# A change to a kernel

A Trainium2 kernel in raw Bass. Each change is traced through the code before it is run; then its result is given, and at the end why.

## The inputs

From the reference program:

~~~python
D_MODEL = 1024
BATCH = 1
SEQ = 256
DEPTH = 4
GRID_W = 64
CTX_LEN = 256
N_MIXERS = 3
N_RWKV = (DEPTH + 2) // 3
N_SSD = (DEPTH + 1) // 3
N_ATTN = DEPTH // 3
NORM_EPS = 1e-6
RW_HEAD = 64
RW_HEADS = D_MODEL // RW_HEAD
RW_DECAY_LORA = 64
RW_A_LORA = 64
RW_GATE_LORA = 128
RW_GN_EPS = 64e-5
SSD_INNER = 2 * D_MODEL
SSD_HEAD = 64
SSD_HEADS = SSD_INNER // SSD_HEAD
SSD_GROUPS = 8
SSD_STATE = 128
SSD_CONV = 3
SSD_CHUNK = 64
SSD_CONV_DIM = SSD_INNER + 2 * SSD_GROUPS * SSD_STATE
SSD_IN_DIM = SSD_INNER + SSD_CONV_DIM + 2 * SSD_HEADS
AT_HEADS = 16
AT_KV_HEADS = 4
AT_HEAD = 64
AT_WINDOW = 128
AT_BLOCK = 128
ROPE_BASE = 10000.0
FFN_DIM = 2816
FFN_CONV = 3
kernel_name = 'hybrid_rwkv_ssd_swa_flow_backbone'
~~~

The reference program's inputs, by name, type and shape:

~~~text
x: float32 [1, 256, 1024]
c: float32 [1, 1024]
ctx: float32 [1, 256, 1024]
c_ctx: float32 [1024]
ada_w: float32 [4, 1024, 6144]
ada_b: float32 [4, 6144]
norm1_g: float32 [4, 1024]
norm2_g: float32 [4, 1024]
ffn_w_in: float32 [4, 1024, 5632]
ffn_conv: float32 [4, 3, 5632]
ffn_w_out: float32 [4, 2816, 1024]
final_g: float32 [1024]
rw_mu: float32 [2, 6, 1024]
rw_wr: float32 [2, 1024, 1024]
rw_wk: float32 [2, 1024, 1024]
rw_wv: float32 [2, 1024, 1024]
rw_wo: float32 [2, 1024, 1024]
rw_w0: float32 [2, 2, 1024]
rw_w1: float32 [2, 2, 1024, 64]
rw_w2: float32 [2, 2, 64, 1024]
rw_a0: float32 [2, 2, 1024]
rw_a1: float32 [2, 2, 1024, 64]
rw_a2: float32 [2, 2, 64, 1024]
rw_g1: float32 [2, 1024, 128]
rw_g2: float32 [2, 128, 1024]
rw_kk: float32 [2, 1024]
rw_ka: float32 [2, 1024]
rw_rk: float32 [2, 16, 64]
rw_ln_g: float32 [2, 1024]
rw_ln_b: float32 [2, 1024]
ssd_w_in: float32 [1, 1024, 6208]
ssd_conv_w: float32 [1, 3, 4096]
ssd_conv_b: float32 [1, 4096]
ssd_dt_bias: float32 [1, 2, 32]
ssd_a_log: float32 [1, 2, 32]
ssd_d: float32 [1, 32]
ssd_norm_g: float32 [1, 2048]
ssd_w_out: float32 [1, 2048, 1024]
at_w_qkv: float32 [1, 1024, 1536]
at_w_o: float32 [1, 1024, 1024]
at_sink: float32 [1, 16]
~~~

## The kernel

This version passes the check below. Parts that the changes do not touch are left out, as marked.

~~~python
from contextlib import ExitStack, contextmanager
import math
import concourse.bass as bass
from concourse import mybir
P = 128
D = 1024
KD = D // P
CTX = 256
SEQ = 256
T = CTX + SEQ
SEG = 256
NCH = T // P
DEPTH = 4
F = 2816
NF = F // P
# ... lines 16 to 23 left out
Q = 64
NQ = T // Q
ORDER_Q = [[0, 1, 2, 3, 4, 5, 6, 7], [3, 2, 1, 0, 7, 6, 5, 4]]
LEVELS = (16, 32)
BLK = 16
BLOCK_STRIDE = 128 * (Q + 1)
# ... lines 30 to 43 left out
class Counts:
# ... lines 45 to 50 left out
        assert label is None or label not in self.marks, label
# ... lines 52 to 54 left out
    def at(self, label, i=None, back=0):
        if self.draft is None:
            return 1
        name, value, loop = self.draft.marks[label]
        if loop is None:
            return value
        step, trips = self.draft.loops[loop][name]
        if i is None:
            return value + (trips - 1) * step
        value -= back * step
        assert value >= 1, (label, value)
        return i * step + value
    def here(self, sem, i=None):
# ... lines 68 to 73 left out
        step, _ = self.draft.loops[self.loop_name][name]
# ... lines 75 to 86 left out
    def loop(self, eng, name, trips, start=0):
        before = dict(self.now)
# ... lines 89 to 92 left out
        for sem, v in list(self.now.items()):
            step = v - before.get(sem, 0)
            if step:
                self.loops.setdefault(name, {})[sem] = (step, trips)
                self.now[sem] = before.get(sem, 0) + trips * step
def getname(sem):
    return sem if isinstance(sem, str) else sem.name
def program(nc, a, out, draft, scratch, blocks_dram, layers=range(DEPTH), mixers=True, only=range(DEPTH)):
    C = Counts(draft)
    ctx = ExitStack()
    with ctx:
# ... lines 104 to 107 left out
        PS = ctx.enter_context(nc.psum_tensor("PS", [P, 8, 512], F32))
        X = sb("X", KD, T)
        H = sb("H", KD * T)
# ... lines 111 to 125 left out
        SEGS = (slice(0, SEG), slice(SEG, T))
# ... lines 127 to 134 left out
        act_done = sem("act_done")
        vec_done = sem("vec_done")
# ... lines 137 to 148 left out
        gram_stored = sem("gram_stored")
# ... lines 150 to 154 left out
        pe, act, vec, pool, sp = nc.tensor, nc.scalar, nc.vector, nc.gpsimd, nc.sync
# ... lines 156 to 165 left out
        def lag(ins, label=None):
            ins.then_inc(vec_done, C.mark(vec_done, label))
            vec.wait_ge(vec_done, C.here(vec_done) - 1 if C.draft is not None else 1)
# ... lines 169 to 184 left out
        def load_unit(i, label, *parts):
            slot = C.now.get("unit", 0) // 2 % 2
            slot_of[label] = slot
            for h in range(2):
# ... lines 189 to 191 left out
                for n, (dst, src) in enumerate(parts):
                    ks = slice(4 * h, min(4 * h + 4, src.shape[1]))
                    last = n == len(parts) - 1
                    sp.dma_start(dst(WR[:, slot])[:, ks], src[:, ks]).then_inc(
# ... lines 196 to 200 left out
        def use_unit(i, label, outs, rhs, nk, first, last, m=P, ready=None):
            slot = C.now.get("w_unit_pe", 0) % 2
            C.mark("w_unit_pe", None)
            for k in range(nk):
# ... lines 205 to 209 left out
                if k == 3:
                    mm.then_inc(w_used, C.mark(w_used, label + ".half" if i is None else None))
# ... lines 212 to 259 left out
        def start_sp():
            sp.dma_start(K[:, 0:2 * P], a["consts"][:, 0:2 * P]).then_inc(
                cond_loaded, C.mark(cond_loaded, None, 16))
            for n, name in enumerate(("c_ctx", "c")):
                src = a["c"][0] if n else a["c_ctx"]
                sp.dma_start(CONDITION[8 * n:8 * n + 8, :], flat1(src)).then_inc(
# ... lines 266 to 285 left out
        def start_pe():
# ... lines 287 to 306 left out
            def transposed(k):
# ... lines 308 to 311 left out
                mm.then_inc(pe_done, C.mark(pe_done, f"xt{k}"))
# ... lines 313 to 344 left out
        def start_act():
# ... lines 346 to 352 left out
            for k in range(KD):
                act.wait_ge(pe_done, C.at(f"xt{k}"))
# ... lines 355 to 368 left out
        def over_inputs(acc, src, label, i, n=KD):
# ... lines 370 to 415 left out
        def square(dst, x, lo, label=None, i=None):
            v(vec.tensor_tensor(dst[:, lo:T], x, x, ALU.mult), label, i)
        def add_squares(src, lo, label=None, i=None):
# ... lines 419 to 424 left out
        RIDES = {"r0": [(0, n) for n in range(4, 12)] + [(1, 0), (1, 1)], "f0": [(1, n) for n in range(2, 12)],
# ... lines 426 to 433 left out
        def ride_pool(at, j):
            l, n = RIDES[at][j]
            for h in range(2):
                if j:
                    pool.wait_ge(vec_done, C.at(f"{at}.half{h}.{j - 1}"))
# ... lines 439 to 505 left out
        def last_halves(tag, units, rhs, r_last):
# ... lines 507 to 510 left out
            for n in range(2):
                o = halves(tag)[n][0]
                for j, (m, r, nk) in enumerate(units):
# ... lines 514 to 525 left out
                    elif r == r_last:
                        mm.then_inc(pe_done, C.mark(pe_done, f"{tag}.half{m}"))
# ... lines 528 to 653 left out
        def mixing_norm_pool(l):
            for k in range(KD):
                pool.wait_ge(act_done, C.at(f"n1{l}.h{k}"))
# ... lines 657 to 688 left out
        G = BIG[:, 0:NF * T].rearrange("p (f t) -> p f t", f=NF)
        CV = WORK[:, 0:2048].rearrange("p (q h t) -> p q h t", q=2, h=2)
# ... lines 691 to 698 left out
        EV = [w.rearrange("p (n t) -> p n t", n=7) for w in (WORK[:, 10496:12288], WORK[:, 13824:15616])]
        EP1, EP2, EU2, EU3, EP4, EP5, EP3 = range(7)
        BA, BB, BC, BD = 0, 1, 2, 6
        PLAIN_BANKS = (4, 5)
# ... lines 703 to 705 left out
        NU_OUT = PAIRS * PARTS
# ... lines 707 to 814 left out
        def ffn_in_act(l):
# ... lines 816 to 825 left out
            def centre(f, h):
                if f:
                    act.wait_ge(vec_done, C.at(lab(f, ("c1", "c2")[h])))
                    src = EV[f % 2][:, EP1:EU2 + 1:2, :] if h == 0 else EV[f % 2][:, EP4:EP5 + 1, :]
                else:
                    act.wait_ge(pair_used(l, f), C.at(lab(f, f"plain{h}")))
                    src = halves_of(PS[:, PLAIN_BANKS[h], :])
# ... lines 833 to 852 left out
        def ffn_in_vec(l):
# ... lines 854 to 889 left out
            def neighbours(f):
# ... lines 891 to 893 left out
                for t in (0, 2):
                    for h in range(2):
                        if t == 0:
                            vec.wait_ge(act_done, C.at(lab(f, f"m{h}")))
                        dst = seg2(CV[:, f % 2, h, :], 0, 1 - t // 2, SEG - t // 2)
# ... lines 899 to 982 left out
        def ffn_pe(l, lo):
            more = l + 1 < DEPTH
# ... lines 985 to 1000 left out
        def ffn_out_pe(l):
# ... lines 1002 to 1005 left out
            late = [j for u, j in ends.items() if u > NU_OUT - 3]
# ... lines 1007 to 1017 left out
            def unit_of(f):
                r = (f - NF) % PARTS
                g11, g21 = (lambda k: G[:, 4 * r + k, SEGS[0]]), (lambda k: G[:, NF // 2 + 4 * r + k, SEGS[0]])
# ... lines 1021 to 1167 left out
        def taps(dst, src, w0, w2, lo, label=None, i=None):
# ... lines 1169 to 1190 left out
        def ffn_vec(l, lo):
            more = l + 1 < DEPTH
# ... lines 1193 to 1200 left out
            for m in range(KD - 1 if more else 0, KD):
# ... lines 1202 to 1204 left out
                if f"fo{l}" in halved_tail and m == KD - 1:
                    leave((vec_done,), f"ffn{l}.front")
                    side_ended(vec, f"ffn{l}")
                    vec.wait_ge(pe_done, C.at(f"fo{l}.half{m}"))
# ... lines 1209 to 1233 left out
        def part(tag, opened, rhs, m, r, bank, lo, k0, k1, last, nk=KD):
# ... lines 1235 to 1248 left out
        def parts_vec(tag, l, banks, r, lo, formed=None):
            v(vec.memset(SS, 0.0))
            v(vec.memset(SQB, 0.0))
            for m in range(KD):
# ... lines 1253 to 1255 left out
                if tag in halved_tail and m == KD - (1 if r else 2):
# ... lines 1257 to 1260 left out
                    for n in range(2):
                        for m in halved:
                            vec.wait_ge(*((w_used, C.at(f"{tag}.w{m}{r}.used")) if n else (pe_done, C.at(f"{tag}.half{m}"))))
# ... lines 1264 to 1331 left out
        def attn_pe(l, lo):
# ... lines 1333 to 1350 left out
            def values(m):
# ... lines 1352 to 1354 left out
                mm.then_inc(pe_done, C.mark(pe_done, f"vt{m}"))
# ... lines 1356 to 1442 left out
        def attn_act(l, lo):
# ... lines 1444 to 1447 left out
            def values(m):
                act.wait_ge(pe_done, C.at(f"vt{m}"))
# ... lines 1450 to 1554 left out
        GROUPS = 8
# ... lines 1556 to 1567 left out
        def ssd_pool(l):
# ... lines 1569 to 1572 left out
            pool.dma_start(DTB, a["ssd_dt_bias"][0].rearrange("d h -> (d h)").unsqueeze(1)).then_inc(
                side_loaded[1], C.mark(side_loaded[1], None, 16))
            pool.dma_start(ALOG, a["ssd_a_log"][0].rearrange("d h -> (d h)").unsqueeze(1)).then_inc(
# ... lines 1576 to 1624 left out
        def ssd_pe(l, lo):
            def gemm(n, q):
                if (n, q) >= (0, 4):
                    n0, q0 = (0, q - 4) if n == 0 else (n, q - 2) if q >= 2 else (n - 1, q + 4)
                    pe.wait_ge(*((vec_done, C.at(f"s{n0}.cv{q0}")) if q0 < 4 else (act_done, C.at(f"s{n0}.zs{q0 - 4}"))))
# ... lines 1630 to 1632 left out
            def transposes(n):
# ... lines 1634 to 1647 left out
                for c in range(NCH):
                    cs = slice(c * P, (c + 1) * P)
# ... lines 1650 to 1757 left out
        def ssd_act(l, lo):
# ... lines 1759 to 1784 left out
            def by_token(n):
                for q in range(2):
                    act.wait_ge(pe_done, C.at(f"s{n}.xt{q}"))
# ... lines 1788 to 1838 left out
            for n in range(GROUPS):
                more = n + 1 < GROUPS
# ... lines 1841 to 1865 left out
        def ssd_vec(l, lo):
            enter(vec, (vec_done,), f"n1{l}")
            Z, E, R, S, S2, Q_, DT, AC_ = DTw
# ... lines 1869 to 1888 left out
            for c in range(NCH):
                cs = slice(c * P, (c + 1) * P)
# ... lines 1891 to 1918 left out
            def steps(n):
# ... lines 1920 to 1968 left out
            for n in range(GROUPS):
                more = n + 1 < GROUPS
# ... lines 1971 to 1990 left out
                if more:
# ... lines 1992 to 1994 left out
                if more:
# ... lines 1996 to 2003 left out
        RKV = BIG[:, 0:12288].rearrange("p (n k t) -> p n k t", n=3, k=KD)
# ... lines 2005 to 2007 left out
        TH, AL, GS = WORK[:, 0:512], WORK[:, 512:1024], WORK[:, 1024:1536]
        W2A, A2A, G2A = WORK[:, 1536:2560], WORK[:, 2560:3584], WORK[:, 10240:11264]
        room = [[BIG, 12288, 20480], [WORK, 11264, 13312], [WORK, 3584, 10240], [WORK, 13312, WORK_N]]
        def work(n):
            for r in room:
                if r[1] + n <= r[2]:
                    r[1] += n
                    return r[0][:, r[1] - n:r[1]]
            raise AssertionError(n)
# ... lines 2017 to 2027 stand in the diff
        NS = [[NSALL[:, s_, d] for s_ in range(2)] for d in range(2)]
        ZB = [sub() for _ in range(2)]
        ZB32 = [z[:, 0:2, :].rearrange("p c (h f) -> p (c h) f", h=2) for z in ZB]
        YT, SQ, YN = (work(T) for _ in range(3))
        RSB = SQ
        WS, US, SP = ([work(Q) for _ in range(2)] for _ in range(3))
        STR = [[work(Q) for _ in range(2)] for _ in range(2)]
        assert room[3][1] <= WORK_N - 40
# ... lines 2036 to 2043 stand in the diff
        PLACE = {"r": 0, "k": 1, "v": 2}
        LORA = {"w": 2, "a": 3, "g": 4}
        LAST_UNIT = {name: f"{name}{KD - 1}" if name in PLACE else name for name, _ in PROJ}
        SLOTS = 2 * KD
        RW_BANKS = (3, 4, 5, 0, 1, 3, 4, 5)
        OUT_W = {2: AA.rearrange("p d (k c) -> p (d k) c", c=P), 3: PN.rearrange("p d (k c) -> p (d k) c", c=P)}
# ... lines 2050 to 2052 left out
        RIDE_STEPS = {0: ((6, 6, 6, 6), (8, 8, 8, 8), (4, 4, 4, 3, 3, 3, 3, 0)),
                      3: ((6, 6, 6, 6), (2, 2, 2, 2), (3, 3, 2, 3, 3, 2, 0, 0))}
        def tok(ch):
            return slice(ch * Q, ch * Q + Q)
        def slot_steps(h):
            i, s = h // 2, h % 2
# ... lines 2059 to 2069 stand in the diff
                    ("O", m, 6, 7) for m in range(3)] + [("P2e", i - 1), ("O", 3, 0, 4), ("P2v", i - 1), ("P3", i - 1),
                                                         ("O", 3, 4, 7)]
            both = (2 * i, 2 * i + 1)
# ... lines 2073 to 2098 stand in the diff
                if k < len(chain):
                    steps.append(chain[k])
                steps += [b[1:] for b in late if b[0] == k]
            if s == 0 and i:
# ... lines 2103 to 2110 stand in the diff
            return ap.rearrange("p (k n) -> p k n", n=n)
        def run(steps):
            for q in range(SLOTS + 1):
                for kind, *at in slot_steps(q):
                    if kind in steps:
                        steps[kind](*at)
        def stage_first(steps, u):
            for kind in STAGED[u]:
                if kind in steps:
                    steps[kind](0)
        def rwkv_sp(l):
            j, t = l // 3, f"r{l}"
            for name, _ in PROJ:
# ... lines 2124 to 2127 left out
                elif name == "g":
# ... lines 2129 to 2133 left out
                if name == "k":
                    enter(sp, (), f"n1{l}")
                    for dst, src in ((W2A, a["rw_w2"][j].rearrange("d r n -> (d r) n")),
                                     (A2A, a["rw_a2"][j].rearrange("d r n -> (d r) n")), (G2A, a["rw_g2"][j])):
                        sp.dma_start(dst, src).then_inc(
# ... lines 2139 to 2141 left out
            for i in range(KD):
                for s_ in range(2):
# ... lines 2144 to 2147 left out
                    for h, hs in enumerate(HALF):
                        dst = bass.AP(wide.tensor, 8 * s_ * BLOCK_STRIDE + h * (Q * Q + Q),
                                      [[Q, Q], [BLOCK_STRIDE, 8], [1, Q]])
                        sp.dma_start(dst, NSALL[hs, s_].rearrange("p d c f -> p (d c) f")).then_inc(
# ... lines 2152 to 2155 left out
                sp.dma_start(BTN[:, :].rearrange("p (i j) -> p i j", j=BLK),
                             bass.AP(wide.tensor, 0, [[BLK * (Q + 1), P], [Q, BLK], [1, BLK]])).then_inc(
# ... lines 2158 to 2164 left out
                sp.dma_start(XB.rearrange("p (x j) -> p x j", j=BLK),
                             narrow.rearrange("(x t j) -> t x j", x=16, j=BLK)).then_inc(
                    inverse_loaded, C.mark(inverse_loaded, f"{t}.t{i}.inverse", 16))
            sp.wait_ge(vec_done, C.at(f"{t}.t{KD - 1}.sd1"))
# ... lines 2169 to 2172 left out
        def rwkv_pe(l, lo):
            t = f"r{l}"
            def mm(o, lhs, rhs, start=True, stop=True):
                return pe.matmul(o, lhs, rhs, start=start, stop=stop)
            def done(ins, label):
                ins.then_inc(pe_done, C.mark(pe_done, f"{t}.{label}"))
            def low_rank(n, w, x, d, bank, label):
                ds = HALF[d]
# ... lines 2181 to 2188 stand in the diff
                pe.wait_ge(act_done, C.at(f"{t}.t{n}.s1"))
                low_rank(n, A2A, AL, 0, 6, f"t{n}.pa0")
                low_rank(n, A2A, AL, 1, 7, f"t{n}.pa1")
            def ks(n):
                pe.wait_ge(act_done, C.at(f"{t}.t{n}.a0"))
                done(mm(PS[:, 6, :], const("blk"), KK), f"t{n}.kks")
            def vt(n):
                pe.wait_ge(act_done, C.at(f"{t}.{2 * n - 1}.bk1") if n else C.at(f"{t}.t{n}.a1"))
                for ch in range(NQ):
                    for hs in HALF:
# ... lines 2199 to 2217 stand in the diff
                            out = bank[hs, 4 * Q + c * Q:4 * Q + c * Q + Q]
                            if d:
                                last = mm(out, AD[hs, d, cs], removed[hs, cs])
                            else:
                                last = mm(out, removed[hs, cs], AD[hs, d, cs])
                    done(last, f"{q}.gt{s}")
            def grams_r(i, s):
# ... lines 2225 to 2230 left out
                elif not lo and (i or s):
                    i0, s0 = (i, 0) if s else (i - 1, 1)
                    pe.wait_ge(vec_done, C.at(f"{t}.{i0}.g1r{s0}"))
                for d in range(2):
                    for c in range(4):
# ... lines 2236 to 2255 stand in the diff
                    cs = tok(ORDER_Q[d][4 * s + c])
                    for hs in HALF:
                        if lo and s == 0:
                            last = mm(PS[hs, 6, c * P:c * P + Q], SD[hs, d, cs], ar[hs, d, 0, cs])
                        else:
                            last = mm(PS[hs, 6, c * P:c * P + P], SD[hs, d, cs], ar[hs, d, :, cs])
# ... lines 2262 to 2268 stand in the diff
                done(last, f"{q}.hb{s}")
            def z_step(q, s, m):
                d, n = q % 2, LEVELS[m]
                if m == 0:
                    pe.wait_ge(act_done, C.at(f"{t}.{q}.n{s}"))
                    pe.wait_ge(vec_done, C.at(f"{t}.{q // 2}.xi{s}"))
# ... lines 2275 to 2281 stand in the diff
                        last = mm(PS[hs, 3 + d, o], NS[d][s][hs, c, :], y[hs, 32:64] if narrow else y[hs, :])
                done(last, f"{q}.z{s}{m}")
            def x_step(q, s, m):
# ... lines 2285 to 2291 stand in the diff
                for c in range(4):
# ... lines 2293 to 2303 stand in the diff
                ch = ORDER_Q[d][c]
                if c % 4 == 0:
                    pe.wait_ge(vec_done, C.at(f"{t}.{q}.xt{c // 4}{len(LEVELS) - 1}"))
                    pe.wait_ge(vec_done, C.at(f"{t}.{q}.g2{c // 4}"))
                    pe.wait_ge(act_done, C.at(f"{t}.t{i}.vt"))
                if c:
                    pe.wait_ge(vec_done, C.at(f"{t}.{q}.st{c - 1}"))
                elif i:
                    pe.wait_ge(vec_done, C.at(f"{t}.{q - 2}.us{NQ - 1}"))
                for hs in HALF:
                    last = mm(PS[hs, d, 0:Q], G2[hs, d, c, 0:Q], VTK[i % 2][hs, tok(ch)], stop=c == 0)
                if c:
                    for hs in HALF:
                        last = mm(PS[hs, d, 0:Q], AR[i % 2][hs, d, 0, tok(ch)], STR[d][c % 2][hs, :], start=False)
                done(last, f"{q}.w{c}")
            def chain_u(q, c):
# ... lines 2320 to 2326 stand in the diff
                ch = ORDER_Q[d][c]
                v_tok, y = VTK[i % 2], PS[:, 2, tok(ch)]
                if c % 4 == 0:
                    pe.wait_ge(act_done, C.at(f"{t}.{q}.bk{c // 4}"))
                pe.wait_ge(vec_done, C.at(f"{t}.{q}.us{c}"))
                if c < NQ - 1:
                    for hs in HALF:
                        mm(PS[hs, d, P:P + Q], BK[hs, d, c, Q:P], v_tok[hs, tok(ch)], stop=False)
                    for hs in HALF:
                        last = mm(PS[hs, d, P:P + Q], BK[hs, d, c, 0:Q], US[d][hs, :], start=False)
                    done(last, f"{q}.sp{c}")
# ... lines 2338 to 2342 left out
                for hs in HALF:
                    mm(y[hs, :], v_tok[hs, tok(ch)], G2[hs, d, c, Q:P], start=first, stop=False)
                for hs in HALF:
                    last = mm(y[hs, :], US[d][hs, :], G1R[hs, d, c, :], start=False, stop=False)
                if c:
                    for hs in HALF:
                        last = mm(y[hs, :], STR[d][c % 2][hs, :], AR[i % 2][hs, d, 1, tok(ch)], start=False,
# ... lines 2350 to 2360 stand in the diff
                pe.wait_ge(act_done, C.at(f"{t}.t{j}.sq"))
                done(mm(PS[:, 6, lo:T], const("blkmean"), SQ[:, lo:T]), f"t{j}.va")
            def post3(j):
                pe.wait_ge(act_done, C.at(f"{t}.t{j}.rs"))
                done(mm(PS[:, 6, lo:T], G2A[:, j * P:j * P + P], GS[:, lo:T]), f"t{j}.gate")
            opened = {}
            def output(m, k0, k1):
# ... lines 2368 to 2375 left out
                for k in range(k0, k1):
                    last = mm(PS[:, RW_BANKS[m], lo:T], OUT_W[m][:, k, :], RKV[:, 0, k, lo:T], k == 0, k == KD - 1)
                if k1 == KD:
                    done(last, f"out{m}")
# ... lines 2380 to 2382 left out
            staging = {"L01": l01, "L23": l23, "KS": ks, "VT": vt, "BV": bv, "GTA": first_grams}
            before_unit = [None, None]
            for n, (name, m) in enumerate(PROJ):
# ... lines 2386 to 2410 left out
            run({"L01": l01, "L23": l23, "KS": ks, "VT": vt, "BV": bv, "GT": grams, "R": grams_r,
                 "H": grams_k, "Z": z_step, "X": x_step, "W": chain_w, "U": chain_u, "S": chain_s, "P2": post2, "P3": post3,
# ... lines 2413 to 2424 left out
        def rwkv_act(l, lo):
            t, B = f"r{l}", B_RW + l // 3
            enter(act, (act_done,), f"n1{l}")
            def copy(dst, src, label):
                s(act.activation(dst, src, ACT.Copy), f"{t}.{label}")
            def kf(n):
                if n:
                    act.wait_ge(vec_done, C.at(f"{t}.t{n - 1}.ad1"))
                    act.wait_ge(pool_done, C.at(f"{t}.t{n - 1}.ar1"))
                s(act.activation(KF, RKV[:, 1, n, :], ACT.Copy, scale=columns(B, 48 + 32 + n, 1)))
                s(act.activation(KK, RKV[:, 1, n, :], ACT.Square, scale=columns(B, 48 + 32 + n, 1)), f"{t}.t{n}.kk2")
            def gate(n, which, d, bank):
                act.wait_ge(pe_done, C.at(f"{t}.t{n}.p{which}{d}"))
                s(act.activation((SIG, AA)[which == "a"][:, d, :], PS[:, bank, :], ACT.Sigmoid,
                                 bias=columns(B, 48 + 16 * (which == "a") + 8 * d + n, 1)),
# ... lines 2440 to 2446 stand in the diff
                gate(n, "a", 0, 6)
                gate(n, "a", 1, 7)
            def replacement(n, d):
                act.wait_ge(vec_done, C.at(f"{t}.ka"))
                if n:
                    act.wait_ge(pe_done, C.at(f"{t}.{2 * n - 2 + d}.hb1"))
                s(act.activation(SD[:, d, :], AA[:, d, :], ACT.Identity, scale=columns(B, 48 + 40 + n, 1),
                                 bias=KA1[:, n:n + 1]), f"{t}.t{n}.sdr{d}")
            def ks(n):
                act.wait_ge(pe_done, C.at(f"{t}.t{n}.kks"))
                s(act.activation(KK, PS[:, 6, :], ACT.Ln, bias=MC[:, 4:5]), f"{t}.t{n}.kkl")
            def kse(n):
                act_last()
                s(act.activation(KK, KK, ACT.Exp, scale=-0.5), f"{t}.t{n}.kkr")
            def pn(n, d):
                act.wait_ge(vec_done, C.at(f"{t}.t{n}.sums{d}"))
                s(act.activation(PN[:, d, :], ARS[:, d, 1, :], ACT.Exp, scale=LOG_W, bias=MC[:, 3:4]), f"{t}.t{n}.pn{d}")
            def pct(n):
                for d in range(2):
                    if n >= 2:
                        act.wait_ge(vec_done, C.at(f"{t}.{2 * n - 4 + d}.st{NQ - 2}"))
                    ends = ARS[:, d, 1, :].rearrange("p (c t) -> p c t", c=NQ)[:, :, (Q - 1, 0)[d]]
                    s(act.activation(PCT[n % 2][:, d, :], ends, ACT.Copy, scale=math.exp(-MID)), f"{t}.t{n}.pct{d}")
# ... lines 2470 to 2473 left out
            def vt(n):
                act.wait_ge(pe_done, C.at(f"{t}.t{n}.vtp"))
                if n >= 2:
                    act.wait_ge(pe_done, C.at(f"{t}.{2 * n - 3}.y{NQ - 1}"))
                copy(VTK[n % 2], PS[:, 7, :], f"t{n}.vt")
            def grams(i, s_):
                for d in range(2):
                    q = 2 * i + d
                    act.wait_ge(pe_done, C.at(f"{t}.{q}.gt{s_}"))
                    if i:
                        act.wait_ge(pe_done, C.at(f"{t}.{q - 2}.z{s_}{len(LEVELS) - 1}"))
# ... lines 2485 to 2505 left out
            def y_end(j):
                act.wait_ge(pe_done, C.at(f"{t}.{2 * j + 1}.y{NQ - 1}"))
# ... lines 2508 to 2526 left out
            for name, m in PROJ:
                cols = slice(lo if name in "rg" else 0, T)
                if name in LORA:
                    dst, func = {"w": (TH, ACT.Tanh), "a": (AL, ACT.Copy), "g": (GS, ACT.Sigmoid)}[name]
# ... lines 2531 to 2543 left out
        def rwkv_pool(l):
# ... lines 2545 to 2553 left out
            def rates(n, d):
                pool.wait_ge(act_done, C.at(f"{t}.t{n}.ax{d}"))
                pool.wait_ge(vec_done, C.at(f"{t}.t{n}.kkn"))
                if n >= 2:
                    pool.wait_ge(pe_done, C.at(f"{t}.{2 * n - 4 + d}.y{NQ - 1}"))
# ... lines 2559 to 2570 left out
            steps = {"ar0": lambda n: rates(n, 0), "ar1": lambda n: rates(n, 1)}
# ... lines 2572 to 2575 left out
        def rwkv_vec(l, lo):
# ... lines 2577 to 2586 left out
            steps, last, own = RIDE_STEPS[l], len(RIDES[t]) - 1, 3 if l else 6
# ... lines 2588 to 2631 left out
            def scan(n, d):
# ... lines 2633 to 2635 left out
                lag(vec.tensor_tensor_scan(ARS[:, d, 1, :], RESET, SIG[:, d, :], 0.0, ALU.mult, ALU.add))
            def sub0(n):
                vec_last()
                lag(vec.tensor_tensor(ARS[:, 0, 0, :], ARS[:, 0, 1, :], SIG[:, 0, :], ALU.subtract), f"{t}.t{n}.sums0")
            def sub1(n):
                vec_last()
                lag(vec.tensor_tensor(c8(ARS[:, 1, 0, :]), c8(ARS[:, 1, 1, :])[:, :, Q - 1:Q].broadcast_to([P, NQ, Q]),
                                    c8(ARS[:, 1, 1, :]), ALU.subtract))
            def sum1(n):
                vec_last()
                lag(vec.tensor_tensor(ARS[:, 1, 1, :], ARS[:, 1, 0, :], SIG[:, 1, :], ALU.add), f"{t}.t{n}.sums1")
            def pr0(n):
                vec.wait_ge(act_done, C.at(f"{t}.t{n}.kkr"))
                lag(vec.tensor_tensor(KK, KK, KF, ALU.mult), f"{t}.t{n}.kkn")
            def pr2(n, d):
                vec.wait_ge(act_done, C.at(f"{t}.t{n}.sdr{d}"))
                lag(vec.tensor_tensor(SD[:, d, :], SD[:, d, :], RKV[:, 1, n, :], ALU.mult))
            def bsum(n):
# ... lines 2654 to 2656 left out
                lag(vec.tensor_tensor(BS[:, lo:T], SD[:, 0, lo:T], SD[:, 1, lo:T], ALU.add))
            def bs(n):
                vec_last()
                lag(vec.scalar_tensor_tensor(BS[:, lo:T], BS[:, lo:T], col(6, n), RKV[:, 0, n, lo:T], ALU.mult, ALU.mult),
                  f"{t}.t{n}.bs")
            def bv(n):
                vec.wait_ge(pe_done, C.at(f"{t}.t{n}.bvp"))
# ... lines 2664 to 2691 stand in the diff
                vec.wait_ge(pe_done, C.at(f"{t}.{i}.gr{s_}"))
                keep = const("si0", 2).rearrange("p (d f) -> p d f", d=2)[:, :, Q:P].unsqueeze(2).broadcast_to([P, 2, 4, Q])
                lag(vec.tensor_tensor(G1R[:, :, 4 * s_:4 * s_ + 4, :], PS[:, 5, :].rearrange("p (d c f) -> p d c f", d=2, c=4),
                                    keep, ALU.mult), f"{t}.{i}.g1r{s_}")
            def grams_k(q, s_):
                d = q % 2
                vec.wait_ge(pe_done, C.at(f"{t}.{q}.h2{s_}"))
                cols = slice(0, Q if lo and s_ == 0 else P)
                lag(vec.tensor_tensor(G2[:, d, 4 * s_:4 * s_ + 4, cols], PS[:, 6, :].rearrange("p (c f) -> p c f", c=4)[:, :, cols],
# ... lines 2701 to 2715 stand in the diff
            def chain_s(q, c):
                i, d = q // 2, q % 2
                if c == NQ - 1:
                    return
                pct = lambda n: PCT[i % 2][:, d, ORDER_Q[d][n]:ORDER_Q[d][n] + 1]
                new = STR[d][(c + 1) % 2]
                vec.wait_ge(pe_done, C.at(f"{t}.{q}.sp{c}"))
                if c:
                    vec.wait_ge(act_done, C.at(f"{t}.{q}.pre{c}"))
                    lag(vec.scalar_tensor_tensor(new, PS[:, d, P:P + Q], pct(c), SP[d], ALU.mult, ALU.add),
                      f"{t}.{q}.st{c}")
                else:
                    vec.wait_ge(act_done, C.at(f"{t}.t{i}.pct{d}"))
                    lag(vec.tensor_scalar(new, PS[:, d, P:P + Q], pct(c), None, ALU.mult), f"{t}.{q}.st{c}")
# ... lines 2730 to 2739 left out
            staging = {"sc0": lambda n: scan(n, 0), "sub0": sub0, "sc1": lambda n: scan(n, 1), "sub1": sub1, "sum1": sum1,
                 "pr0": pr0, "pr2a": lambda n: pr2(n, 0), "pr2b": lambda n: pr2(n, 1), "bsum": bsum, "bs": bs, "BVv": bv,
                 "rm0": lambda n: removal(n, 0), "rm1": lambda n: removal(n, 1),
# ... lines 2743 to 2765 left out
        def _(sp):
# ... lines 2767 to 2773 left out
        def _(pool):
# ... lines 2775 to 2780 left out
        def _(pe):
# ... lines 2782 to 2792 left out
        def _(act):
# ... lines 2794 to 2803 left out
        def _(vec):
# ... lines 2805 to 2820 left out
def shape_constants():
# ... lines 2822 to 2836 left out
    inv = (f(10000.0) ** (-np.arange(0, 32, 2, dtype=f) / f(32))).astype(f)
# ... lines 2838 to 2859 left out
def kernel(**inputs):
# ... lines 2861 to 2864 left out
    consts, attn, _, _ = shape_constants()
# ... lines 2866 to 2880 left out
    _, _, draft = build(None)
    nc, arrays, _ = build(draft)
# ... lines 2883 to 2885 left out
~~~

## The check

Each version is built for the chip and then run in the instruction-level simulator with its race detector on. The run must end, and the outputs must be finite and agree with the reference within bounds. A version can fail by a data race, a semaphore race, a deadlock, NaN or inf, wrong values, a read of memory that it has not written, or a refusal by the build. The simulator fills memory that was never written with NaN and refuses most reads of bytes that still belong to an earlier tile.

## Change 1, to the kernel above

~~~diff
--- before.py
+++ after.py
@@ -2017,11 +2017,12 @@
         both_d = lambda n: work(2 * n).rearrange("p (d t) -> p d t", d=2)
         by_chunk = lambda n: work(2 * NQ * n).rearrange("p (d c f) -> p d c f", d=2, c=NQ)
         AR = [H[:, 2048 * n:2048 * n + 2048].rearrange("p (d n t) -> p d n t", d=2, n=2) for n in range(2)]
-        AD, SD, SIG, AA, PN = (both_d(T) for _ in range(5))
+        AD0, SD, SIG, AA, PN = (both_d(T) for _ in range(5))
         ARS = work(2048).rearrange("p (d n t) -> p d n t", d=2, n=2)
         VTK = [work(T) for _ in range(2)]
         RESET, KF, KK, BS = (work(T) for _ in range(4))
-        INV = work(4 * T).rearrange("p (d h c f) -> p d h c f", d=2, h=2, c=NQ)
+        INV = work(2 * T).rearrange("p (d c f) -> p d c f", d=2, c=NQ)
+        TURN = work(T).rearrange("p (d c f) -> p d c f", d=2, c=4)
         G2, BK, G1R = by_chunk(P), by_chunk(P), by_chunk(Q)
         sub = lambda: work(4 * Q).rearrange("p (c f) -> p c f", c=4)
         NSALL = work(16 * Q).rearrange("p (s d c f) -> p s d c f", s=2, d=2, c=4)
@@ -2036,8 +2037,8 @@
         PCT = [WORK[:, n:n + 2 * NQ].rearrange("p (d c) -> p d c", d=2) for n in (WORK_N - 40, WORK_N - 24)]
         KA1 = WORK[:, WORK_N - 8:WORK_N]
         HALF = (slice(0, Q), slice(Q, P))
-        INVX = INV.rearrange("p d h c f -> p (d h) c f")
         XB = work(BLK * BLK)
+        ADS = [AD0, both_d(T)]
         XBS = XB.rearrange("p (s d c j) -> p s d c j", s=2, d=2, c=4)
         BIJ = BTN[:, :].rearrange("p (i j) -> p i j", j=BLK)
         PROJ = (("k", 2), ("w", 1), ("a", 4), ("r", 0), ("g", 5), ("v", 3))
@@ -2059,11 +2060,9 @@
             chain = [(k, 2 * ((h - 1) // 2) + d, 4 * ((h - 1) % 2) + c) for c in range(4) for k in "WUS" for d in range(2)]
             chain = chain if h else []
             if h == SLOTS:
-                steps, at = [], {1: "P1", 5: "P2", 7: "P2e", 11: "P2v", 13: "P3"}
+                steps = []
                 for n, step in enumerate(chain):
                     steps.append(step)
-                    if n in at:
-                        steps.append((at[n], i - 2))
                     if n % 2:
                         steps.append(("O", n // 12, n // 2 % 6, n // 2 % 6 + 1))
                 return steps + [("YE", i - 1), ("O", 2, 0, 3), ("P1", i - 1), ("O", 2, 3, 6), ("P2", i - 1)] + [
@@ -2073,26 +2072,30 @@
             more = i + 1 < KD
             levels = [(k, q, s, m) for m in range(len(LEVELS)) for k in "ZX" for q in both]
             early, late = [], []
-            for k, step in ((2, ("R", i, s)), (3 - 2 * s, ("H", both[0], s)), (6 - 3 * s, ("H", both[1], s))):
-                early.append((k, *step))
-            late.append((5, "Rv", i, s))
-            at = (20, 21, 23, 24) if s == 0 else (2, 4, 6, 8)
-            early.append((at[0] - 1, "E", i, s))
+            at = ((10, 12, 14, 16) if i else (20, 21, 23, 24)) if s == 0 else (2, 3, 5, 6)
             early += [(at[n // 2], *step) for n, step in enumerate(levels)]
             if s == 0:
-                early.append((0, "IB", i))
+                if i == 0:
+                    early += [(0, "IB", 0), (0, "kf", 1), (0, "TS", 1)]
+                early += [(6, "R", i, 0), (8, "H", both[0], 0), (11, "H", both[1], 0), (at[0] - 1, "E", i, 0)]
+                late.append((9, "Rv", i, 0))
                 if more:
                     late += [(k, n, i + 1) for k, n in (
-                        (1, "kf"), (3, "TS"), (9, "L01"), (11, "L23"), (12, "sc0"), (13, "TL"), (13, "KS"), (14, "sub0"),
-                        (15, "sc1"), (18, "KE"), (19, "sub1"), (21, "sum1"), (21, "pr0"), (23, "pn0"))]
-                if i >= 2:
-                    late += [(k, n, i - 2) for k, n in ((15, "P1"), (17, "P2"), (20, "P2e"), (21, "P2v"), (23, "P3"))]
-            elif more:
-                early += [(12, "GT", i + 1, 0), (14, "GT", i + 1, 1)]
-                late += [(k, n, i + 1) for k, n in (
-                    (0, "pn1"), (1, "ax0"), (2, "ar0"), (3, "pr1a"), (3, "ax1"), (4, "pr2a"), (4, "ar1"), (5, "rm0"),
-                    (5, "pr1b"), (6, "ad0"), (7, "pr2b"), (9, "rm1"), (10, "ad1"), (14, "pct"), (15, "VT"), (16, "bsum"),
-                    (17, "bs"), (20, "BV"), (24, "BVv"), (24, "sd0"), (24, "sd1"))]
+                        (0, "L01"), (2, "L23"), (2, "sc0"), (3, "TL"), (3, "sub0"), (4, "KS"), (4, "sc1"), (5, "sub1"),
+                        (6, "KE"), (6, "sum1"), (7, "pn0"), (8, "pr0"), (9, "pn1"), (9, "ax0"), (10, "ar0"), (10, "rm0"),
+                        (11, "ax1"), (12, "ar1"), (12, "ad0"), (13, "rm1"), (14, "ad1"))]
+            else:
+                early += [(0, "E", i, 1), (2, "R", i, 1), (4, "H", both[0], 1), (7, "H", both[1], 1)]
+                late.append((5, "Rv", i, 1))
+                if more:
+                    early += [(0, "GT", i + 1, 0), (8, "GT", i + 1, 1)]
+                    late += [(k, n, i + 1) for k, n in (
+                        (3, "pct"), (5, "pr1a"), (6, "pr2a"), (8, "pr1b"), (9, "pr2b"), (9, "IB"), (10, "bsum"), (11, "bs"),
+                        (12, "sd0"), (13, "sd1"), (14, "VT"), (18, "BV"), (20, "BVv"))]
+                if i + 2 < KD:
+                    late += [(18, "kf", i + 2), (20, "TS", i + 2)]
+                if i:
+                    late += [(k, n, i - 1) for k, n in ((9, "P1"), (11, "P2"), (13, "P2e"), (14, "P2v"), (16, "P3"))]
             steps = []
             for k in range(25):
                 steps += [e[1:] for e in early if e[0] == k]
@@ -2103,8 +2106,8 @@
                 steps.append(("YE", i - 1))
             return steps
         STAGED = (("kf", "L01"), ("L23", "TL"), ("KS", "sc0", "sub0"), ("KE", "sc1", "sub1", "sum1", "pn0", "pn1"),
-                  ("ax0", "ax1", "pct", "pr0", "ar0", "ar1", "VT"), ("pr1a", "pr1b", "pr2a", "pr2b", "bsum", "bs"),
-                  ("BV", "BVv", "rm0", "ad0", "rm1", "ad1"), ("GTA", "sd0", "sd1"))
+                  ("ax0", "ax1", "pct", "pr0", "ar0", "ar1", "VT"), ("rm0", "ad0", "rm1", "ad1", "pr1a", "pr1b", "pr2a", "pr2b"),
+                  ("bsum", "bs", "BV", "BVv"), ("GTA", "sd0", "sd1"))
         def second(d, n):
             return lambda ap: ap.rearrange("p (k h n) -> p k h n", h=2, n=n)[:, :, 1 - d, :]
         def blocks_of(ap, n):
@@ -2181,8 +2184,8 @@
                 done(mm(PS[:, bank, :], w[ds, n * P:n * P + P], x[ds, :]), label)
             def l01(n):
                 if n:
-                    pe.wait_ge(vec_done, C.at(f"{t}.{2 * n - 1}.g20"))
-                    pe.wait_ge(act_done, C.at(f"{t}.{2 * n - 1}.bk0"))
+                    pe.wait_ge(vec_done, C.at(f"{t}.t{n - 1}.bv"))
+                    pe.wait_ge(act_done, C.at(f"{t}.t{n - 1}.vt"))
                 low_rank(n, W2A, TH, 0, 6, f"t{n}.pw0")
                 low_rank(n, W2A, TH, 1, 7, f"t{n}.pw1")
             def l23(n):
@@ -2199,19 +2202,20 @@
                         last = mm(PS[hs, 7, tok(ch)], RKV[hs, 2, n, tok(ch)], const("cent")[hs, hs])
                 done(last, f"t{n}.vtp")
             def bv(n):
-                pe.wait_ge(vec_done, C.at(f"{t}.{2 * n - 1}.g21") if n else C.at(f"{t}.t{n}.kkn"))
+                pe.wait_ge(vec_done, C.at(f"{t}.t{n - 2}.out") if n >= 2 else C.at(f"{t}.{2 * n - 1}.g21") if n else
+                           C.at(f"{t}.t{n}.kkn"))
                 pe.wait_ge(vec_done, C.at(f"{t}.t{n}.bs"))
                 done(mm(PS[:, 6, lo:T], const("blk"), BS[:, lo:T]), f"t{n}.bvp")
             def grams(i, s):
                 for d in range(2):
                     q = 2 * i + d
-                    if s:
+                    if i:
+                        pe.wait_ge(vec_done, C.at(f"{t}.{q - 2}.xt{s}{len(LEVELS) - 1}"))
+                    elif s:
                         pe.wait_ge(act_done, C.at(f"{t}.{q}.n0"))
-                    elif i:
-                        pe.wait_ge(vec_done, C.at(f"{t}.{q - 2}.xt1{len(LEVELS) - 1}"))
                     pe.wait_ge(vec_done, C.at(f"{t}.t{i}.ad{d}"))
                     pe.wait_ge(pool_done, C.at(f"{t}.t{i}.ar{d}"))
-                    bank, removed = PS[:, 3 + d, :], AR[i % 2][:, d, 0, :]
+                    bank, removed, AD = PS[:, 3 + d, :], AR[i % 2][:, d, 0, :], ADS[i % 2]
                     for c in range(4):
                         cs = tok(ORDER_Q[d][4 * s + c])
                         for hs in HALF:
@@ -2236,20 +2240,21 @@
                         cs = tok(ORDER_Q[d][4 * s + c])
                         for hs in HALF:
                             o = slice((4 * d + c) * Q, (4 * d + c) * Q + Q)
-                            last = mm(PS[hs, 5, o], AD[hs, d, cs], AR[i % 2][hs, d, 1, cs])
+                            last = mm(PS[hs, 5, o], ADS[i % 2][hs, d, cs], AR[i % 2][hs, d, 1, cs])
                 done(last, f"{i}.gr{s}")
             def grams_k(q, s):
                 i, d = q // 2, q % 2
                 if d:
                     pe.wait_ge(vec_done, C.at(f"{t}.{q - 1}.g2{s}"))
                     pe.wait_ge(act_done, C.at(f"{t}.{q - 1}.bk{s}"))
-                elif s == 0:
+                elif s:
+                    pe.wait_ge(vec_done, C.at(f"{t}.{q + 1}.g20"))
+                    pe.wait_ge(act_done, C.at(f"{t}.{q + 1}.bk0"))
+                elif i + 1 < KD:
+                    pe.wait_ge(act_done, C.at(f"{t}.t{i + 1}.kkl"))
+                else:
                     pe.wait_ge(vec_done, C.at(f"{t}.t{i}.bv"))
                     pe.wait_ge(act_done, C.at(f"{t}.t{i}.vt"))
-                elif i >= 2:
-                    pe.wait_ge(vec_done, C.at(f"{t}.t{i - 2}.out"))
-                else:
-                    pe.wait_ge(act_done, C.at(f"{t}.t{i + 1}.kkl"))
                 pe.wait_ge(vec_done, C.at(f"{t}.t{i}.sd{d}"))
                 ar = AR[i % 2]
                 for c in range(4):
@@ -2262,7 +2267,7 @@
                 done(last, f"{q}.h2{s}")
                 for c in range(4):
                     cs = tok(ORDER_Q[d][4 * s + c])
-                    for n, src in enumerate((AD, SD)):
+                    for n, src in enumerate((ADS[i % 2], SD)):
                         for hs in HALF:
                             o = slice(c * P + n * Q, c * P + n * Q + Q)
                             last = mm(PS[hs, 7, o], src[hs, d, cs], half_const("id64")[hs, :])
@@ -2275,7 +2280,7 @@
                 else:
                     pe.wait_ge(vec_done, C.at(f"{t}.{q | 1}.xx{s}{m - 1}") if d else C.at(f"{t}.{q}.xt{s}{m - 1}"))
                 for c in range(4):
-                    y = INV[:, d, d, 4 * s + c, :]
+                    y = TURN[:, d, c, :] if d else INV[:, d, 4 * s + c, :]
                     narrow = d == 0 and n == 32
                     o = slice(c * 32, c * 32 + 32) if narrow else slice(c * Q, c * Q + Q)
                     for hs in HALF:
@@ -2285,7 +2290,10 @@
                 d, n = q % 2, LEVELS[m]
                 pe.wait_ge(act_done, C.at(f"{t}.{q}.zc{s}{m}"))
                 if m == 0:
-                    pe.wait_ge(act_done, C.at(f"{t}.{q}.n1"))
+                    if s == 0:
+                        pe.wait_ge(act_done, C.at(f"{t}.{q}.n1"))
+                    elif q // 2 + 1 < KD:
+                        pe.wait_ge(act_done, C.at(f"{t}.{q + 2}.n0"))
                 elif d == 0:
                     pe.wait_ge(vec_done, C.at(f"{t}.{q | 1}.xx{s}{m - 1}"))
                 bank = PS[:, 3 + d, 4 * Q:]
@@ -2293,11 +2301,11 @@
                     for hs in HALF:
                         out = bank[hs, c * 32:c * 32 + 32]
                         if d:
-                            last = mm(blocks_of(out, n), ZB[d][hs, c, :], second(d, n)(INV[hs, d, 0, 4 * s + c, :]))
+                            last = mm(blocks_of(out, n), ZB[d][hs, c, :], second(d, n)(INV[hs, d, 4 * s + c, :]))
                         elif n < 32:
-                            last = mm(blocks_of(out, n), INV[hs, d, 1, 4 * s + c, :], second(d, n)(ZB[d][hs, c, :]))
+                            last = mm(blocks_of(out, n), TURN[hs, d, c, :], second(d, n)(ZB[d][hs, c, :]))
                         else:
-                            last = mm(out, INV[hs, d, 1, 4 * s + c, :], ZB32[d][hs, c, :])
+                            last = mm(out, TURN[hs, d, c, :], ZB32[d][hs, c, :])
                 done(last, f"{q}.xy{s}{m}")
             def chain_w(q, c):
                 i, d = q // 2, q % 2
@@ -2320,7 +2328,7 @@
                 d = q % 2
                 pe.wait_ge(act_done, C.at(f"{t}.{q}.ws{c}"))
                 for hs in HALF:
-                    last = mm(PS[hs, d, Q:P], INV[hs, d, 0, c, :], WS[d][hs, :])
+                    last = mm(PS[hs, d, Q:P], INV[hs, d, c, :], WS[d][hs, :])
                 done(last, f"{q}.u{c}")
             def chain_s(q, c):
                 i, d = q // 2, q % 2
@@ -2350,11 +2358,7 @@
                                   stop=d == 1 and c == NQ - 1)
                 done(last, f"{q}.y{c}")
             def post2(j):
-                if j + 3 < KD:
-                    pe.wait_ge(act_done, C.at(f"{t}.t{j + 3}.kkl"))
-                elif j + 2 < KD:
-                    pe.wait_ge(vec_done, C.at(f"{t}.{2 * j + 5}.g20"))
-                elif j + 1 < KD:
+                if j + 1 < KD:
                     pe.wait_ge(vec_done, C.at(f"{t}.{2 * j + 3}.g21"))
                 else:
                     pe.wait_ge(vec_done, C.at(f"{t}.t{j - 1}.out"))
@@ -2440,7 +2444,7 @@
                   f"{t}.t{n}." + {"w": "s", "a": "a"}[which] + str(d))
             def l01(n):
                 if n:
-                    act.wait_ge(vec_done, C.at(f"{t}.t{n - 1}.sd1"))
+                    act.wait_ge(vec_done, C.at(f"{t}.t{n - 1}.sums1"))
                 gate(n, "w", 0, 6)
                 gate(n, "w", 1, 7)
             def l23(n):
@@ -2664,28 +2668,28 @@
                 lag(vec.tensor_tensor(RKV[:, 2, n, lo:T], RKV[:, 2, n, lo:T], PS[:, 6, lo:T], ALU.mult), f"{t}.t{n}.bv")
             def removal(n, d):
                 vec_last()
-                lag(vec.tensor_tensor(AA[:, d, :], AA[:, d, :], KK, ALU.mult))
+                lag(vec.tensor_tensor(ADS[n % 2][:, d, :], AA[:, d, :], KK, ALU.mult))
             def decayed_removal(n, d):
                 vec_last()
                 vec.wait_ge(act_done, C.at(f"{t}.t{n}.pn{d}"))
-                lag(vec.scalar_tensor_tensor(AD[:, d, :], AA[:, d, :], -1.0, PN[:, d, :], ALU.mult, ALU.mult),
+                lag(vec.scalar_tensor_tensor(ADS[n % 2][:, d, :], ADS[n % 2][:, d, :], -1.0, PN[:, d, :], ALU.mult, ALU.mult),
                   f"{t}.t{n}.ad{d}")
             def decayed_key(n, d):
                 vec_last()
                 lag(vec.tensor_tensor(SD[:, d, :], SD[:, d, :], PN[:, d, :], ALU.mult), f"{t}.t{n}.sd{d}")
-            half_inv = lambda q, s_, h: INV[:, q % 2, h, 4 * s_:4 * s_ + 4, :]
-            flat_inv = lambda q, s_, h: half_inv(q, s_, h).rearrange("p c f -> p (c f)")
             def expand(i, s_):
                 vec.wait_ge(inverse_loaded, C.at(f"{t}.t{i}.inverse"))
                 keep = half_const("tri16").rearrange("p (b j) -> p b j", j=BLK).unsqueeze(1).broadcast_to([P, 4, 4, BLK])
                 for d in range(2):
                     if i:
                         vec.wait_ge(pe_done, C.at(f"{t}.{2 * i - 2 + d}.u{4 * s_ + 3}"))
-                    dst = INV[:, d, 1 - d, 4 * s_:4 * s_ + 4, :].rearrange("p c (b j) -> p c b j", j=BLK)
-                    lag(vec.tensor_tensor(dst, XBS[:, s_, d].unsqueeze(2).broadcast_to([P, 4, 4, BLK]), keep, ALU.mult))
+                    dst = INV[:, d, 4 * s_:4 * s_ + 4, :] if d else TURN[:, d, :, :]
+                    lag(vec.tensor_tensor(dst.rearrange("p c (b j) -> p c b j", j=BLK), XBS[:, s_, d].unsqueeze(2).broadcast_to([P, 4, 4, BLK]), keep, ALU.mult))
                 vec_last()
-                half = lambda x: x[:, :, 4 * s_:4 * s_ + 4, :].rearrange("p d c f -> p d (c f)")
-                lag(vec.transpose(half(INVX[:, 0:4:3]), half(INVX[:, 1:3])), f"{t}.{i}.xi{s_}")
+                flat = lambda x: x.rearrange("p c f -> p (c f)")
+                inv, turned = (flat(INV[:, d, 4 * s_:4 * s_ + 4, :]) for d in range(2)), [flat(TURN[:, d]) for d in range(2)]
+                lag(vec.transpose(next(inv), turned[0]))
+                lag(vec.transpose(turned[1], next(inv)), f"{t}.{i}.xi{s_}")
             def grams_r(i, s_):
                 if lo and s_ == 0:
                     return
@@ -2701,15 +2705,15 @@
                                     by4(tri(d)[:, cols]), ALU.mult), f"{t}.{q}.g2{s_}")
             def x_step(q, s_, m):
                 d, n = q % 2, LEVELS[m]
-                y = half_inv(q, s_, 0).rearrange("p c (k h n) -> p c k h n", h=2, n=n)[:, :, :, 1 - d, :]
+                y = INV[:, d, 4 * s_:4 * s_ + 4, :].rearrange("p c (k h n) -> p c k h n", h=2, n=n)[:, :, :, 1 - d, :]
                 level = second(d, n)(half_const(f"lev{n}_{1 - d}")).unsqueeze(1).broadcast_to([P, 4, 32 // n, n])
                 vec.wait_ge(pe_done, C.at(f"{t}.{q}.xy{s_}{m}"))
                 lag(vec.copy_predicated(y, level.bitcast(mybir.dt.int32), PS[:, 3 + d, 4 * Q:4 * Q + P].rearrange(
                     "p (c k n) -> p c k n", c=4, n=n)), f"{t}.{q}.xt{s_}{m}")
                 if n < 32 and d:
                     vec_last()
-                    both = lambda h: INV[:, :, h, 4 * s_:4 * s_ + 4, :].rearrange("p d c f -> p d (c f)")
-                    lag(vec.transpose(both(1), both(0)), f"{t}.{q}.xx{s_}{m}")
+                    flat = lambda x: x.rearrange("p d c f -> p d (c f)")
+                    lag(vec.transpose(flat(TURN), flat(INV[:, :, 4 * s_:4 * s_ + 4, :])), f"{t}.{q}.xx{s_}{m}")
             def chain_u(q, c):
                 vec.wait_ge(pe_done, C.at(f"{t}.{q}.u{c}"))
                 lag(vec.tensor_copy(US[q % 2], PS[:, q % 2, Q:P]), f"{t}.{q}.us{c}")
~~~

### Trace

1. Hunks in order.
 - Allocation: `AD0`; `INV` halves to [d, c=8, f]; new `TURN` [d, 4, f], one half at a time; `ADS = [AD0, both_d(T)]` after `XB`.
 - `slot_steps`: E, R, H, GT, L01, KS, rm/ad, sd, kf, IB and P1 to P3 move; `STAGED` puts rm/ad before pr1.
 - PE waits change in `l01`, `bv`, `grams`, `grams_k`, `post2` (banks 3, 4, 6, 7).
 - `z_step`, `x_step`, `chain_u` take the new INV/TURN indices; `x_step` gains a wait on `{q + 2}.n0`.
 - ACT `l01` waits `sums1`, formerly `sd1`.
 - Vector: `removal` writes ADS, not AA; `expand` and the `x_step` transposes use TURN.

2. Space. `work` is first fit. AD0..PN take 5×1024, ARS 2048, VTK 1024: BIG 12288 to 20480, exactly full. RESET..BS fill 11264 to 13312. INV 1024, TURN 512, G2 2048, BK 2048, G1R 1024 fill 3584 to 10240 exactly. The last room gets NSALL to 14336, ZB 14848, YT/SQ/YN 16384, WS/US/SP 16768, STR 17024, XB 17280, ADS[1] 18304. The old end was 17792, so growth is 512 elements. WORK_N is in a left-out line, so the total cannot be tested against it; the 40-element assert precedes XB and ADS[1].

3. Can `expand(i, 1)` overwrite TURN while PE still reads it for half 0? Readers are Z with d=1 and X with d=0. Vector ran `xt0` at m=1 for both q in slot 2i (k=16, or 24 for i=0), each after `pe_done` of `xy`, and those matmuls follow every TURN reader. E(i,1) comes in slot 2i+1. Ordered. Inside `expand`, `vec_last()` precedes the first transpose, and the second reads INV[1], written two instructions earlier. INV itself is guarded by `u{4 * s_ + 3}` of pair i-1: u3 is issued in slot 2i-1, u7 in slot 2i, both before the E that needs them.

4. ADS reuse. rm0(i+1) at slot 2i, k=10 writes ADS[(i+1)%2]; the last reader is the `hb1` of pair i-1, PE slot 2i-1, k=7. Vector has by then waited for `u4` at k=2 and 3 of slot 2i, which PE issues later, and matmuls complete in order. For n=2 this is slot 2 after slot 1. Closed.

5. Does `removal` read AA before ACT wrote it, now that it precedes pr1? It follows pr0, which waits on `kkr`; ACT issues that after both `a` gates on the same counter. Ordered. ACT rewrites AA in l23(n) after kf(n), whose line `C.at(f"{t}.t{n - 1}.ad1")` covers removal(n-1). SIG's last reader is `sums1`. PN: pn(n) waits on sums(n), which vector issues after sd(n-1).

6. Banks 6 and 7, middle pair i=3. L01(4) at slot 6, k=0 waits bv(3), vt(3); KS(4) waits a0; H(6,0) at k=8 waits kkl(4). H(7,0) waits g2 and bk of 6; in slot 7, H(6,1) waits g20, bk0 of 7. P2(2) waits g21 of 7; VT(4) waits bk1 of 7; P3(2) waits rs; BV(4) waits out(2). L01(5) waits bv(4), vt(4). Every reader is waited for. Pair 7: H(14,0) waits bv(7), vt(7); P2(7) waits out(6). No label points forward, so no cycle appears here.

7. Banks 3 and 4. `grams` writes columns 256 up of bank 3+d and ACT reads them to give `n{s}`. GT(i+1,0) is now at k=0 of slot 2i+1, before Z(·,1,0) at k=2; formerly it was at k=12, after all levels of pair i. Its own write waits `{q - 2}.xt0` at the last level, so vector's earlier read is over.

8. Does anything hold Z back while ACT still reads that gram? Take i=0, slot 1. PE order is GT(1,0) into banks 3 and 4, W(0,0), W(1,0), Z(0,1,0), Z(1,1,0); levels enter `early` before R. Z with m=0 waits only `{q}.n{s}`, that is 0.n1, and `{q // 2}.xi{s}`, that is 0.xi1. Both belong to pair 0. ACT's read of pair 1 ends with 2.n0 (bank 3) and 3.n0 (bank 4). Z writes columns 0 to 255 of those same banks, all partitions.

9. A transitive path? 0.xi1 comes from vector's E(0,1), which depends on pair 0's inverse, not pair 1's gram. The W steps wait on xt, g2, vt of pair 0 and, for i>0, us7 of pair i-1. None follows 2.n0. The new `C.at(f"{t}.{q + 2}.n0")` stands in `x_step`, after Z. In the old order Z for s=0 was covered because `xi0` needed the DMA of both gram halves, hence n1; that cover does not reach the next pair's gram.

10. Are disjoint columns enough? The Trainium skill's PSUM page says a TensorE write and a ScalarE read of one bank and quadrant collide even at disjoint columns, and that guarding must be by bank. Two short W steps separate GT from Z, so the overlap is also likely in time. It recurs for i=0 to 6.

11. Remaining places. GT(i+1,1) at k=8 follows X, which did wait for n0. kf(i+2) waits ad1, ar1. pr1a and pr1b wait hb1 of H(2i,1) at k=4 and H(2i+1,1) at k=7, issued before k=5 and k=8. IB and TS bodies and the scan waits are left out.

12. Weighing: data order holds throughout, space is undecided by the printed lines, and one pair of accesses is unordered by bank: Z of half 1 against ACT's read of the next pair's first gram in banks 3 and 4. The forecast is a PSUM bank conflict; the doubt is whether the detector judges by bank or by bytes, since the bytes do not overlap.

Verdict before the run: it fails with a data race (chance of passing: 42 in 100).

### Result

The version failed with a data race.

~~~text
PsumBankConflict: PSUM bank conflict (core 0): PE WRITE(PS) and the earlier Activation READ(PS) both use PSUM bank 3, partitions 0-31, and nothing orders them: the earlier instruction is Activation instruction #131 and engine PE is only synchronized with Activation instructions through #130.
Prior Instruction I-22979 : ACT Activation wait:S[gram_stored]>=64 out=[dt.float32@WORK_set+13312:[[18400, 128], [1, 256]]] in=[dt.float32@PS_set+1792:[[4096, 128], [1, 256]], 0, 1, 0] func=ActivationFunctionType.Copy  update:S[act_done]++1
Current Instruction I-5289 :  PE Matmult wait:S[vec_done]>=623 out=[dt.float32@PS_set+1536:[[4096, 64], [1, 64]]] in=[dt.float32@WORK_set+3840:[[18400, 64], [1, 64]], dt.float32@WORK_set+13824:[[18400, 64], [1, 64]]] start_tensor_calc=True stop_tensor_calc=True tile_size=(64, 64) tile_position=(0, 0) 
~~~

## Trying a fix

Step 8 found it. Current I-5289 writes bank 3 from 1536 with operands 3840 (INV, half 1) and 13824 (NSALL, half 1): Z with d=0. Prior I-22979, Activation #131, reads 1792 into 13312: the next pair's n0. The n0 wait belongs in `z_step`, for both directions.

~~~diff
--- before.py
+++ after.py
@@ -2278,4 +2278,6 @@
                     pe.wait_ge(act_done, C.at(f"{t}.{q}.n{s}"))
                     pe.wait_ge(vec_done, C.at(f"{t}.{q // 2}.xi{s}"))
+                    if s and q // 2 + 1 < KD:
+                        pe.wait_ge(act_done, C.at(f"{t}.{q + 2}.n0"))
                 else:
                     pe.wait_ge(vec_done, C.at(f"{t}.{q | 1}.xx{s}{m - 1}") if d else C.at(f"{t}.{q}.xt{s}{m - 1}"))
~~~

Z of half 1 now starts in bank 3 + d only after the next pair's n0 read of that bank, for pairs 0 to 6. No cycle appears: that n0 needs GT at k=0 and the half-0 Z of its own pair, both issued before Z at k=2. The wait in `x_step` becomes redundant and harmless. The risk is a second fault hidden behind the first, likely in the moved steps whose bodies are left out. Chance of passing: 80 in 100.

The patched version passed the check.

The run confirms that this was the version's only fault the check finds; the patched version was not run on a chip. The patch cures it and gives up the overlap of half-1 Z with the next pair's n0 read. The try's "the half-0 Z of its own pair" is wrong: `{q - 2}.z{s_}` names the preceding pair, the one whose half-1 Z waits, and n0 also waits on `gram_stored`. The try's claim that no cycle appears rests in part on left-out lines of the ACT and SP programs; the passing run is what shows that there is none.

## Why change 1 failed

The rule, from the Trainium skill's PSUM page and the message alike: order engines by bank and quadrant, not by columns. Before the change, GT of the next pair stood at k=12, behind levels that ended at k=8, so Z never met that read.

A chip is exposed too: that page says a TensorE write meeting a ScalarE read in one bank and quadrant collides even at disjoint columns, raising an error and returning wrong reads. On a chip: not run.

The trace in hindsight. The forecast was right, by the right cause. Steps 8 and 9 decided it, and step 10 supplied the bank rule.

The result settles step 12's doubt: the checker judges by bank, as the columns do not overlap. Step 2's space doubt closes as well: the message's row of 18400 elements puts `PCT` and `KA1` in the last 40, from 18360 up, and the recounted end of 18304 lies 56 elements below them.

Step 9's account of `xi0` needing both gram halves rests on left-out lines, and step 11 leaves the IB and TS bodies open. No second fault was named, and the patched version's pass shows none.

To carry over. When a change issues the next round's matmul earlier into a PSUM bank that the current round still writes, check that every other matmul into the same quadrants of that bank is ordered before or after the other engine's read of the new result, even at disjoint columns; a wait placed one matmul group later does not cover the group before it.
